# A change to a kernel

A Trainium2 kernel in Tile. Each change is traced through the code before it is run; then its result is given, and at the end why.

## The inputs

From the reference program:

~~~python
D_MODEL = 1024
BATCH = 1
SEQ = 256
DEPTH = 1
N_MIXERS = 2
EPS = 1e-6
ATT_Q_HEADS = 16
ATT_KV_HEADS = 4
ATT_GROUP = ATT_Q_HEADS // ATT_KV_HEADS
ATT_HEAD_DIM = 64
WINDOW = 128
ATT_BLOCK = 128
REL_BUCKETS = 32
REL_MAX_DIST = 128
RET_HEADS = 4
RET_QK_DIM = D_MODEL // RET_HEADS
RET_V_DIM = 2 * RET_QK_DIM
RET_CHUNK = 128
ROPE_BASE = 10000.0
FFN_HIDDEN = -(-8 * D_MODEL // (3 * 256)) * 256
DEPTH_2 = 2
GRID_W = 64
CTX_LEN = 256
LN_EPS = 1e-5
HEAD_DIM = 64
N_HEADS_A = D_MODEL // (2 * HEAD_DIM)
V_DIM = 2 * HEAD_DIM
QK_W = N_HEADS_A * 2 * HEAD_DIM
V_W = N_HEADS_A * V_DIM
ATTN_OUT = V_W
ATTN_SCALE = HEAD_DIM ** -0.5
Q_BLOCK = 128
ROPE_AXIS_PAIRS = HEAD_DIM // 4
CHUNK = 128
SGU_GROUPS = 4
SGU_W = D_MODEL // 2
SGU_GC = SGU_W // SGU_GROUPS
AB_IN = 2 * QK_W + V_W + 2 * SGU_W
AB_OUT = ATTN_OUT + SGU_W
AB_SPLITS = [QK_W, 2 * QK_W, 2 * QK_W + V_W, 2 * QK_W + V_W + SGU_W]
POOL_WINDOWS = (2, 4, 8, 16)
N_POOL_GROUPS = len(POOL_WINDOWS)
P_HEADS = 8
def setup_inputs(seed=0):
    out = dict(first_inputs(seed))
    for name, value in second_inputs(seed + 1).items():
        if name != "x":
            out[name + "_2"] = value
    return out
def setup_inputs(seed=0):
    import zlib
    import numpy as np
    out = dict(_drawn_inputs(seed))
    spreads = {}
    factors = {'att_sink': 64.0,
     'mix_norm_pre': 3.535,
     'mix_norm_post': 2.702,
     'ffn_norm_post': 3.246,
     'ada_b_2': 2.995,
     'diff_lam_2': 5.476,
     'diff_norm_g_2': 23.652,
     'sgu_ln_g_2': 22.225,
     'sgu_ln_b_2': 45.488,
     'sgu_b_2': 7.431,
     'pool_scale_2': 4.878}
    for name, (base, spread) in spreads.items():
        noise = np.random.default_rng([zlib.crc32(name.encode()), seed]).standard_normal(out[name].shape)
        drawn = base * np.exp(spread * noise) if base else spread * noise
        out[name] = __import__('jax').numpy.asarray(drawn.astype(out[name].dtype))
    for name, factor in factors.items():
        out[name] = (out[name] * factor).astype(out[name].dtype)
    return out
~~~

## The kernel

This version passes the check below. Parts that the changes do not touch are left out, as marked.

~~~python
import math
from contextlib import ExitStack
import numpy as np
import concourse.bass as bass
import concourse.tile as tile
from concourse import mybir
from concourse._compat import with_exitstack
F32 = mybir.dt.float32
F32R = mybir.dt.float32r
F16 = mybir.dt.float16
I32 = mybir.dt.int32
U32 = mybir.dt.uint32
AF = mybir.ActivationFunctionType
OP = mybir.AluOpType
AX = mybir.AxisListType.X
P = 128
D = 1024
KD = 8
NTOK = 256
FFT = 22
EPS = 1e-6
LN_EPS = 1e-5
ALPHA = 4.0 ** 0.25
LAM_INIT = 0.8 - 0.6 * math.exp(-0.3 * 0)
NEG = -3.0e38
GSC = 16384.0
PAIRS = [(a, 16 // (a + 1)) for a in range(16)]
NCAND = sum(n for _, n in PAIRS)
C_MPRE, C_MPOST, C_FPRE, C_FPOST = 0, 8, 16, 24
# ... lines 30 to 36 stand in the diff
class _Weights:
    def __init__(self, plan, load, split):
        self.plan, self.load, self.split = plan, load, split
        self.raw, self.parts = {}, {}
        self.loaded = self.done = self.used = 0
    def load_to(self, n):
        while self.loaded < min(n, len(self.plan)):
            self.raw[self.loaded] = self.load(self.plan[self.loaded][1])
            self.loaded += 1
    def split_to(self, n):
        while self.done < min(n, len(self.plan)):
            self.load_to(self.done + 1)
            r = self.raw.pop(self.done)
            self.parts[self.done] = self.split(r, self.plan[self.done][2])
            self.done += 1
            self.load_to(self.done + LOOK)
    def ahead(self, n):
        self.split_to(self.used + n)
    def use(self, key, look=LOOK):
        assert self.plan[self.used][0] == key, (self.plan[self.used][0], key)
        self.split_to(self.used + 1 + look)
        w = self.parts.pop(self.used)
# ... lines 59 to 66 stand in the diff
    for g in AB_ORDER:
        p += [(("ab", g, k), t["ab_in"][g, k], "pool" if g == AB_ORDER[-1] else None) for k in range(4)]
    p += [(("abo", k), t["ab_out"][k], BIG[AB_OUT_ORDER.index(k) % 2] if k in AB_OUT_ORDER[-TAIL:] else None) for k in AB_OUT_ORDER]
    for li in range(2):
        if li == 1:
            p += [(("pi", k), t["pool_in"][k], "pool" if k == 0 else None) for k in range(8)]
            p += [(("pg", k), t["pool_grp"][k], "big") for k in range(2)]
            p += [(("po", k), t["pool_out"][k], BIG[k % 2] if k >= 8 - TAIL else None) for k in range(8)]
        p += [(("wn", li, k), t["wn"][li, k], "pool" if k == 0 else None) for k in range(8)]
        p += [(("wq", li, g), t["wq"][li, g - 8], "pool" if g in Q_POOL else None) for g in range(8, 16)]
# ... lines 77 to 84 left out
O_TAIL = 2
BIG = ("big", "big")
AB_PUMPS = (1,) * 7 + (0,)
KEEP = 2
ADA_AT = 36
AB_ORDER = (2, 0, 6, 7, 3, 4, 5, 1)
# ... lines 91 to 95 left out
def tile_two_blocks(ctx: ExitStack, tc: tile.TileContext, t: dict, taps=None):
# ... lines 97 to 99 left out
    const = ctx.enter_context(tc.tile_pool(name="const", bufs=1))
# ... lines 101 to 103 left out
    p_lo = ctx.enter_context(tc.tile_pool(name="lo", bufs=3))
    p_h = ctx.enter_context(tc.tile_pool(name="hT", bufs=1))
    p_big = ctx.enter_context(tc.tile_pool(name="big", bufs=7))
    p_s1 = ctx.enter_context(tc.tile_pool(name="s1", bufs=5))
# ... lines 108 to 110 left out
    ps_mm = ctx.enter_context(tc.tile_pool(name="mm", bufs=8, space=bass.MemoryType.PSUM))
    p_dr = ctx.enter_context(tc.tile_pool(name="dr", bufs=1, space=bass.MemoryType.DRAM))
    ctx.enter_context(tc.manual_schedule())
    adma = nc.scalar.dma_start
    vec, act, pool, pe, dma = nc.vector, nc.scalar, nc.gpsimd, nc.tensor, nc.sync.dma_start
    def tap(name, src, view=None):
        if name in taps:
            dma(out=taps[name] if view is None else view(taps[name]), in_=src)
    def tap_acc(name, acc):
        if name in taps:
            for i in range(4):
                y = s1(512)
                vec.tensor_copy(out=y, in_=acc[i])
                tap(name, y, lambda a, i=i: a[i // 2 * P:i // 2 * P + P, i % 2 * 512:i % 2 * 512 + 512])
    def mm(shape):
        n = int(np.prod(shape[1:]))
        v = ps_mm.tile([P, 512], F32, tag="mm", name="mm")[:, 0:n]
        return v.rearrange("p (a b) -> p a b", b=shape[2]) if len(shape) == 3 else v
# ... lines 129 to 131 left out
    def s1(n=256, dt=F32):
        return p_s1.tile([P, 512], dt, tag="s1", name="s1")[:, 0:n]
# ... lines 134 to 137 left out
    def big(dt=F32):
        return p_big.tile([P, 4096], dt, tag="big", name="big")
    def big_T(dt, n=16):
        b = big(dt).rearrange("p (k n) -> p k n", n=NTOK)
# ... lines 142 to 147 left out
    def load(src):
        r = p_raw.tile([P, 1024], F32, tag="raw", name="raw")
        dma(out=r, in_=src)
        return r
    def hilo(src, hi, lo, eng=None):
        act.activation(out=hi, in_=src, func=AF.Copy)
        (eng or vec).tensor_tensor(out=lo, in0=src, in1=hi.bitcast(F32), op=OP.subtract)
    spare = []
    def split(r, eng):
        if eng and "big" in eng:
            if not spare:
                b = big(F32R).rearrange("p (z c) -> p z c", z=4)
                spare.extend([(b[:, 0], b[:, 1]), (b[:, 2], b[:, 3])])
            hi, lo = spare.pop(0)
        else:
            hi = p_hi.tile([P, 1024], F32R, tag="hi", name="hi")
            lo = p_lo.tile([P, 1024], F32R, tag="lo", name="lo")
        hilo(r, hi, lo, pool if eng and "pool" in eng else vec)
        return hi, lo
    W = _Weights(_plan(t), load, split)
    def mm3(out, parts):
        n = len(parts)
        for i, (sh, sl, mh, ml) in enumerate(parts):
# ... lines 171 to 173 left out
    def gemm_t(out, w, hT):
        wh, wl = [x.rearrange("p (k c) -> p k c", c=P) for x in w]
        mm3(out, [(wh[:, k, :], wl[:, k, :], hT[0][:, k, :], hT[1][:, k, :]) for k in range(KD)])
    def gemm_n(acc, sT, w, first, last, halves=(0, 1)):
        (sh, sl), (wh, wl) = sT, w
        cs = [slice(c * 512, c * 512 + 512) for c in range(2)]
        for hf in halves:
            o = acc[hf * 2:hf * 2 + 2]
            tk = slice(hf * P, hf * P + P)
            for c in range(2):
                pe.matmul(o[c], lhsT=sh[:, tk], rhs=wh[:, cs[c]], start=first, stop=False)
# ... lines 185 to 192 left out
    def gemm_rows(acc, sTs, keys, first=True, pumps=0, tail=2):
        n = len(sTs)
        for k in range(n - tail):
            gemm_n(acc, sTs[k], W.use(keys[k], ramp(n - k, tail)), first and k == 0, False)
            pump(pumps)
        return [(sTs[k], W.use(keys[k], ramp(n - k, tail))) for k in range(n - tail, n)]
    def gemm_tail(acc, tail, hf):
        tk = slice(hf * P, hf * P + P)
        for c in range(2):
            cs = slice(c * 512, c * 512 + 512)
            for i, ((sh, sl), (wh, wl)) in enumerate(tail):
# ... lines 204 to 209 left out
    def fill(budget):
        credit[0] = min(credit[0] + budget, 4.0) if fill_q else 0.0
        while fill_q and credit[0] > 0:
            c, f = fill_q.pop(0)
            f()
            credit[0] -= c
    def fill_all():
        while fill_q:
            fill_q.pop(0)[1]()
    pending = []
    def pump(n):
        while n > 0 and pending:
            try:
                next(pending[0])
                n -= 1
            except StopIteration:
                pending.pop(0)
    def drain():
        pump(10 ** 6)
    mods = [const.tile([P, 48], F32, name=f"mod{i}") for i in range(4)]
    def ada(w, row, mod, bcol, chunks, group=8, loaded=None, also=None):
        chunks = list(chunks)
        nxt = None if loaded else load(w[chunks[0]])
        for i, j in enumerate(chunks):
            if loaded:
                r = loaded[i]
            else:
                r = nxt
                if i + 1 < len(chunks):
                    nxt = load(w[chunks[i + 1]])
            todo = [(r, row, mod)]
            if also:
                todo.insert(0, (also[2], *also[:2]))
            for o, c, m in todo:
                vec.scalar_tensor_tensor(out=o, in0=r, scalar=1.0, in1=c, op0=OP.mult, op1=OP.mult,
                                         accum_out=m[:, j:j + 1])
                if m is not mod:
                    yield
            if j % group == group - 1:
# ... lines 249 to 254 stand in the diff
        return row
    def row_of(col8):
        b = mm([P, P])[0:8, :]
        pe.transpose(b, col8, ident)
        o = s1(P)[0:8, :]
        act.activation(out=o, in_=b, func=AF.Copy)
        d = p_dr.tile([8, P], F32, tag="row", name="row")
        dma(out=d, in_=o)
        return row_dma(d[:, :].rearrange("a b -> (a b)").unsqueeze(0))
    def row_pe(col8):
        out = t4()
        for q in range(2):
            b = mm([P, 4, P])
            for i in range(4):
                pe.matmul(b[:, i, :], lhsT=col8[:, q * 4 + i:q * 4 + i + 1].to_broadcast([P, P]), rhs=ident,
                          start=True, stop=True)
            act.activation(out=out[:, q * 512:q * 512 + 512], in_=b.rearrange("p a b -> p (a b)"), func=AF.Copy)
        return out
    def row_dma(src):
        r = t4()
        dma(out=r, in_=src.partition_broadcast(P))
# ... lines 276 to 278 left out
        vec.tensor_tensor(out=o, in0=a, in1=b, op=OP.mult)
        return o
    def fold(sc, sh, g=None, b=None):
        s = c8()
        if g is None:
            vec.tensor_scalar(out=s, in0=sc, scalar1=1.0, scalar2=None, op0=OP.add)
            return s, sh
        vec.scalar_tensor_tensor(out=s, in0=sc, scalar=1.0, in1=g, op0=OP.add, op1=OP.mult)
# ... lines 287 to 289 left out
        vec.scalar_tensor_tensor(out=o, in0=sc, scalar=1.0, in1=b, op0=OP.add, op1=OP.mult)
        vec.tensor_tensor(out=o, in0=o, in1=sh, op=OP.add)
        return s, o
    def ln_fold(li, mod):
        o = li * 16
        return fold(mod[:, 32:40], mod[:, 24:32], cols[:, C_LNG + o:C_LNG + o + 8], cols[:, C_LNB + o:C_LNB + o + 8])
    def T_banks(qs=range(4)):
        return {q: mm([P, 2, NTOK]) for q in qs}
    def T_half(bs, src, hf):
        for q, b in bs.items():
            for i in range(2):
                dc = q * 2 + i
                pe.transpose(b[:, i, hf * P:hf * P + P], src[:, hf, dc * P:dc * P + P], ident)
    def T_out(bs, sc, sh, dst, tapname=None, on_vec=(1, 3)):
        for q, b in bs.items():
            f = s1(512).rearrange("p (a b) -> p a b", b=NTOK)
            for i in range(2):
                dc = q * 2 + i
                a, o = sc[:, dc:dc + 1], sh[:, dc:dc + 1]
                if q in on_vec:
                    vec.tensor_scalar(out=f[:, i, :], in0=b[:, i, :], scalar1=a, scalar2=o, op0=OP.mult, op1=OP.add)
# ... lines 311 to 315 left out
    def T_part(bs, fs, q, hf, sc, sh, dst, e1, e2, e3):
        f, tk = fs[q].rearrange("p (a b) -> p a b", b=NTOK), slice(hf * P, hf * P + P)
        for i in range(2):
            a, o = sc[:, q * 2 + i:q * 2 + i + 1], sh[:, q * 2 + i:q * 2 + i + 1]
            if e1 is act:
                act.activation(out=f[:, i, tk], in_=bs[q][:, i, tk], func=AF.Identity, scale=a, bias=o)
            elif e1:
                e1.tensor_scalar(out=f[:, i, tk], in0=bs[q][:, i, tk], scalar1=a, scalar2=o, op0=OP.mult, op1=OP.add)
        hi, lo = [d[:, 2 * q:2 * q + 2, tk] for d in dst]
        if e2:
            e2.activation(out=hi, in_=f[:, :, tk], func=AF.Copy)
        if e3:
            e3.tensor_tensor(out=lo, in0=f[:, :, tk], in1=hi.bitcast(F32), op=OP.subtract)
    def rsqrt(out, var, eps, mul=1.0):
        n = out.shape[-1]
        v = sm(n)
        vec.tensor_scalar(out=v, in0=var, scalar1=mul, scalar2=eps, op0=OP.mult, op1=OP.add)
        pool.tensor_tensor(out=out, in0=v, in1=mhalf[:, 0:n], op=OP.pow)
    def rms_scale(chunks):
        ss = sm(2)
        for i in range(2):
            act.activation(out=s1(512), in_=chunks[i], func=AF.Square, scale=D ** -0.5, accum_out=ss[:, i:i + 1])
        v = sm(1)
        vec.scalar_tensor_tensor(out=v, in0=ss[:, 0:1], scalar=EPS, in1=ss[:, 1:2], op0=OP.add, op1=OP.add)
# ... lines 340 to 342 left out
    def rms_mul(src, dst, hf, r):
        c, d = [chunks_of(z)[hf * 2:hf * 2 + 2] for z in (src, dst)]
        act.activation(out=d[0], in_=c[0], func=AF.Copy, scale=r)
        vec.tensor_scalar(out=d[1], in0=c[1], scalar1=r, scalar2=None, op0=OP.mult)
    def rms_half(src, dst, hf):
        rms_mul(src, dst, hf, rms_scale(chunks_of(src)[hf * 2:hf * 2 + 2]))
    def rms_rows(acc, row, hf):
        r = rms_scale(acc[hf * 2:hf * 2 + 2])
        y = [s1(512) for _ in range(2)]
# ... lines 352 to 354 left out
    def rms_residual(yr, X, hf):
        y, r = yr
        for i, x in enumerate(chunks_of(X)[hf * 2:hf * 2 + 2]):
            vec.scalar_tensor_tensor(out=x, in0=y[i], scalar=r, in1=x, op0=OP.mult, op1=OP.add)
# ... lines 359 to 365 left out
        vec.bn_aggr(out=mv, in_=st_[:, 0:k, :])
# ... lines 367 to 369 left out
    def ln_acc(acc, grow, X, i, stats):
        x, c = chunks_of(X)[i], i % 2
        tmp = s1(512)
        vec.tensor_tensor(out=tmp, in0=acc[i], in1=grow[:, c * 512:c * 512 + 512], op=OP.mult)
        vec.scalar_tensor_tensor(out=x, in0=x, scalar=ALPHA, in1=tmp, op0=OP.mult, op1=OP.add)
        vec.bn_stats(out=stats[:, c, :], in_=x)
    def ln_scale(stats):
        mv, r = sm(2), sm(1)
        vec.bn_aggr(out=mv, in_=stats)
# ... lines 379 to 382 left out
        vec.scalar_tensor_tensor(out=nb, in0=mu, scalar=-1.0, in1=r, op0=OP.mult, op1=OP.mult)
        return r, nb
    def ln_norm(X, n, i, rn, eng):
        x, o, (r, nb) = chunks_of(X)[i], chunks_of(n)[i], rn
        if eng is act:
            act.activation(out=o, in_=x, func=AF.Identity, scale=r, bias=nb)
        else:
            eng.tensor_scalar(out=o, in0=x, scalar1=r, scalar2=nb, op0=OP.mult, op1=OP.add)
    def new_stats():
        return p_c8.tile([P, 2, 6], F32, tag="st", name="st")
    def T_last(bs, fs, out):
        for q, e in ((0, (act, None, None)), (1, (vec, None, None)), (0, (None, act, vec)), (1, (None, act, None)),
                     (3, (vec, None, None)), (1, (None, None, vec)), (2, (act, act, vec)), (3, (None, act, vec))):
            T_part(bs, fs, q, 1, *out, *e)
    def T_room():
        b = big()
        return [b[:, 512 * q:512 * q + 512] for q in range(4)]
    def ln_last(acc, tail, grow, X, n, lgrow, lbrow, store):
        st_ = [new_stats() for _ in range(2)]
        xc, nn = chunks_of(X), chunks_of(n)
        def aff(i, eng, part):
            row = (lgrow, lbrow)[part][:, i % 2 * 512:i % 2 * 512 + 512]
            eng.tensor_tensor(out=xc[i], in0=(nn, xc)[part][i], in1=row, op=(OP.mult, OP.add)[part])
            if part:
# ... lines 407 to 424 left out
        for i in (2, 3):
            s = slice(i % 2 * 512, i % 2 * 512 + 512)
            vec.scalar_tensor_tensor(out=xc[i], in0=nn[i], scalar=r, in1=lbrow[:, s], op0=OP.mult, op1=OP.add)
            store(i, xc[i])
    def ln_residual(acc, tail, grow, X, n, out, mid=None):
        st_ = [new_stats() for _ in range(2)]
# ... lines 431 to 437 left out
        bs = T_banks()
# ... lines 439 to 441 left out
        fs = T_room()
        T_part(bs, fs, 0, 0, *out, act, act, pool)
        ln_acc(acc, grow, X, 3, st_[1])
        q1 = ln_scale(st_[1])
        T_part(bs, fs, 1, 0, *out, act, act, pool)
        T_part(bs, fs, 2, 0, *out, vec, None, None)
# ... lines 448 to 450 left out
        T_part(bs, fs, 3, 0, *out, vec, None, None)
        T_part(bs, fs, 2, 0, *out, None, act, pool)
        T_part(bs, fs, 3, 0, *out, None, act, pool)
# ... lines 454 to 456 left out
        T_last(bs, fs, out)
        if mid:
            mid(1)
    def affine(X, n, lgrow, lbrow, engines):
        for i, (xc, nn) in enumerate(zip(chunks_of(X), chunks_of(n))):
# ... lines 462 to 464 left out
            e.tensor_tensor(out=xc, in0=xc, in1=lbrow[:, s], op=OP.add)
    cols = const.tile([P, NCOLS], F32, name="cols")
    kst = const.tile([P, NK], F32, name="kst")
    xn = big().rearrange("p (z s d) -> p z s d", z=2, s=2)
    X, N = xn[:, 0], xn[:, 1]
    xspill = p_dr.tile([NTOK, D], F32, name="xspill")
    gspill = p_dr.tile([P, NTOK // 8, P, 8], F32, name="gspill")
    crow = t4()
    rb = const.tile([32, 16], F32, name="rb")
    sink = const.tile([P, 16], F32, name="sink")
    oh = t4(512)
    msk = t4(512)
# ... lines 477 to 515 stand in the diff
    kT = B2[:, 2048:2560].rearrange("p (j n) -> p j n", n=NTOK)
    vR = B2[:, 2560:3072].rearrange("p (s c) -> p s c", c=NTOK)
    kv = B2[:, 3072:4096].rearrange("p (s c) -> p s c", c=512)
# ... lines 519 to 539 stand in the diff
            k = k2 * 2 + kk
            w = slice(kk * 512, kk * 512 + 512)
            for hf in range(2):
                tk = slice(hf * P, hf * P + P)
# ... lines 544 to 561 stand in the diff
        if i:
            W.load_to(W.used + 2)
        dma(out=biases[i], in_=bass.AP(tensor=bt.tensor, offset=bt.offset + 8 * i * 512,
                                       ap=[[1, P], [512, 8], [1, 384]]))
    def q_tile(j):
        b = mm([P, NTOK])
        gemm_t(b, W.use(("q", j), 1), hT)
        act.activation(out=qT[:, j, :], in_=b, func=AF.Copy, scale=0.125)
    for hf in range(2):
        act.activation(out=kv[:, hf, :], in_=acc[hf], func=AF.Copy)
    q_tile(0)
    b = mm([P, 2, NTOK])
    for j in range(2):
        for hf in range(2):
            pe.matmul(b[:, j, (1 - hf) * P:(2 - hf) * P], lhsT=kv[:, hf, j * P:j * P + P], rhs=rev, start=True, stop=True)
    act.activation(out=kT, in_=b, func=AF.Copy)
    b = mm([P, 2, NTOK])
# ... lines 579 to 585 stand in the diff
    st = {}
    def a_scores(u):
        j, par = divmod(u, 2)
        kt, g = j // 4, j % 4
        head = (2 * kt + par) * 4 + g
        pr = slice(64 * par, 64 * par + 64)
        sk = sink[:, head:head + 1]
        b = mm([P, 2, NTOK])
        for hf in range(2):
            pe.matmul(b[:, hf, :], lhsT=qT[pr, j, hf * P:hf * P + P], rhs=kT[pr, kt, :], start=True, stop=True)
        lg = s1(512).rearrange("p (s q) -> p s q", q=NTOK)
        for hf in range(2):
            vec.tensor_tensor(out=lg[:, hf, :], in0=b[:, hf, :],
                              in1=biases[head // 8][:, head % 8, P * hf:P * hf + NTOK], op=OP.add)
        m = sm(2)
        vec.tensor_reduce(out=m, in_=lg, axis=AX, op=OP.max)
        nm = sm(2)
        vec.tensor_scalar(out=nm, in0=m, scalar1=sk, scalar2=-1.0, op0=OP.max, op1=OP.mult)
        st["l", u] = lg, nm, sk
    def a_exp(u):
        lg, nm, sk = st.pop(("l", u))
        dn = sm(4)
        for hf in range(2):
# ... lines 609 to 612 left out
    def a_norm(u):
        lg, dn = st.pop(("e", u))
        rc = sm(2)
        vec.tensor_tensor(out=rc, in0=dn[:, 0:2], in1=dn[:, 2:4], op=OP.add)
        vec.reciprocal(out=rc, in_=rc)
        vec.tensor_scalar(out=lg[:, 0, :], in0=lg[:, 0, :], scalar1=rc[:, 0:1], scalar2=None, op0=OP.mult)
        act.activation(out=lg[:, 1, :], in_=lg[:, 1, :], func=AF.Copy, scale=rc[:, 1:2])
        st["p", u] = lg
    def a_transpose(u):
        lg = st.pop(("p", u))
        b = mm([P, 2, NTOK])
        for s in range(2):
            for hf in range(2):
                pe.transpose(b[:, s, hf * P:hf * P + P], lg[:, hf, s * P:s * P + P], ident)
        pT = pT_buf[u % 8]
        act.activation(out=pT, in_=b, func=AF.Copy)
        st["t", u] = pT
    def a_values(u):
        j, par = divmod(u, 2)
        pT = st.pop(("t", u))
        if par == 0:
            st["o", j] = mm([P, NTOK])
        o = st["o", j]
        kvh = 2 * (j // 4) + par
        for s in range(2):
            pe.matmul(o[64 * par:64 * par + 64, :], lhsT=vR[:, s, kvh * 64:kvh * 64 + 64], rhs=pT[:, s, :],
                      start=(s == 0), stop=(s == 1))
    def a_out(j):
        hilo(st.pop(("o", j)), oTh[:, j, :], oTl[:, j, :])
    acc_o = []
    def o_tile(k):
        if k == 0:
# ... lines 645 to 654 stand in the diff
            a_norm(u - 2)
        if u < 16:
            a_scores(u)
# ... lines 658 to 663 stand in the diff
            a_values(u - 4)
        if u < 16:
            a_exp(u)
        if u % 2 == 0 and u // 2 + 1 < 8:
# ... lines 668 to 674 stand in the diff
    gemm_tail(acc, tail, 0)
    y0 = rms_rows(acc, prow, 0)
    drain()
    s2c, b2c = fold(mod1[:, 32:40], mod1[:, 24:32], cols[:, C_FPRE:C_FPRE + 8])
    rms_residual(y0, X, 0)
    gemm_tail(acc, tail, 1)
    y1 = rms_rows(acc, prow, 1)
    rx = rms_scale(chunks_of(X)[0:2])
    rms_residual(y1, X, 1)
    bs = T_banks()
    hT = hT_tiles()
# ... lines 686 to 688 left out
    out, fs = (s2c, b2c, hT), T_room()
    T_part(bs, fs, 0, 0, *out, act, act, pool)
    T_part(bs, fs, 2, 0, *out, vec, None, None)
    rms_mul(X, N, 1, rx)
    T_part(bs, fs, 1, 0, *out, act, act, pool)
    T_part(bs, fs, 3, 0, *out, vec, None, None)
    T_part(bs, fs, 2, 0, *out, None, act, pool)
    T_part(bs, fs, 3, 0, *out, None, act, pool)
    T_half(bs, N, 1)
    T_last(bs, fs, out)
    W.ahead(2)
    cT = big_T(F32R, 8)
    CB = big()
# ... lines 702 to 704 left out
    dma(out=ccrow, in_=t["c_ctx"].partition_broadcast(P))
    dma(out=crow2, in_=t["c_2"].partition_broadcast(P))
    for hf in range(2):
        dma(out=N[:, hf, :], in_=t["ctx"][hf * P:hf * P + P, :])
    mod2, mod3, modc = mods[1], mods[2], mods[3]
    pending.append(ada(t["ada2"][0], crow2, mod2, C_AB2, range(0, 16), also=(ccrow, modc, CB[:, 0:1024])))
    pending.append(ada(t["ada1"], crow, mod1, C_AB1, range(40, 48)))
    pending.append(ada(t["ada2"][0], crow2, mod2, C_AB2, range(16, 40)))
# ... lines 713 to 715 left out
    def ff_post(j, b):
        a = s1()
        act.activation(out=a, in_=b[:, 0, :], func=AF.Silu)
        u = s1()
        vec.tensor_tensor(out=u, in0=a, in1=b[:, 1, :], op=OP.mult)
        hilo(u, uT[j][0], uT[j][1])
    prev = None
    for j in range(FFT):
        b = mm([P, 2, NTOK])
        gemm_t(b[:, 0, :], W.use(("fi", j, 0)), hT)
        if j == 0:
            silu_row(ccrow)
            silu_row(crow2)
        if prev is not None:
            ff_post(*prev)
        pump(2 if j < 16 else 1)
        gemm_t(b[:, 1, :], W.use(("fi", j, 1)), hT)
# ... lines 733 to 741 left out
    acc = [mm([P, 512]) for _ in range(4)]
    for k in range(FFT - 4):
        if k == FFT - 6:
            prow = row_of(cmul(mod1[:, 40:48], cols[:, C_FPOST:C_FPOST + 8]))
        gemm_n(acc, uT[k], W.use(("fo", k)), k == 0, False)
        pump(k % 2)
    tail = gemm_rows(acc, uT[-4:], [("fo", k) for k in range(FFT - 4, FFT)], False, 0)
    sc, sh = fold(mod2[:, 8:16], mod2[:, 0:8])
    QB = big()
# ... lines 751 to 753 left out
    kT = big().rearrange("p (h n) -> p h n", n=512)
    vA = big().rearrange("p (s c) -> p s c", c=D)
    lam = const.tile([P, 4], F32, name="lam")
    def rope(o, hf):
        x3 = o.rearrange("p (g z f) -> p g z f", z=2, f=32)
        a, bb = x3[:, :, 0, :], x3[:, :, 1, :]
        cs = cosT[:, hf, 0:32].unsqueeze(1).to_broadcast([P, 8, 32])
        sn = sinT[:, hf, 0:32].unsqueeze(1).to_broadcast([P, 8, 32])
        r = t4(512)
        r3 = r.rearrange("p (g z f) -> p g z f", z=2, f=32)
        tb = s1(512).rearrange("p (z g f) -> p z g f", z=2, f=32)
        vec.tensor_tensor(out=tb[:, 0], in0=bb, in1=sn, op=OP.mult)
        vec.tensor_tensor(out=tb[:, 1], in0=a, in1=sn, op=OP.mult)
        vec.tensor_tensor(out=r3[:, :, 0, :], in0=a, in1=cs, op=OP.mult)
        vec.tensor_tensor(out=r3[:, :, 1, :], in0=bb, in1=cs, op=OP.mult)
        pool.tensor_tensor(out=r3[:, :, 0, :], in0=r3[:, :, 0, :], in1=tb[:, 0], op=OP.subtract)
        pool.tensor_tensor(out=r3[:, :, 1, :], in0=r3[:, :, 1, :], in1=tb[:, 1], op=OP.add)
        return r
    def nat_T(r, dst):
        b = mm([P, 4, P])
        for i in range(4):
            pe.transpose(b[:, i, :], r[:, i * P:i * P + P], ident)
        act.activation(out=dst, in_=b, func=AF.Copy)
    todo = []
    def do_next():
        if todo:
            todo.pop(0)()
    def ab_evac(gidx, o4):
        q4 = gidx % 2 * 4
        q5 = gidx % 2 * 512
        if gidx < 4:
# ... lines 785 to 788 left out
            def ctx_copy(hf):
                rs[2 + hf] = t4(512)
                act.activation(out=rs[2 + hf], in_=o4[2 + hf], func=AF.Copy)
            steps = [lambda: rot(0), lambda: rot(1), lambda: nat_T(rs[0], dst[:, q4:q4 + 4, off:off + P]),
                     lambda: nat_T(rs[1], dst[:, q4:q4 + 4, off + P:off + 2 * P])]
            todo.extend(steps[i] for i in ((0, 2, 1, 3) if gidx == 1 else range(4)))
            if gidx >= 2:
                todo.append(lambda: [ctx_copy(hf) for hf in range(2)])
                todo.append(lambda: [nat_T(rs[2 + hf], dst[:, q4:q4 + 4, hf * P:hf * P + P]) for hf in range(2)])
        elif gidx < 6:
            todo.insert(0, lambda: [act.activation(out=vA[:, (i + 2) % 4, q5:q5 + 512], in_=o4[i], func=AF.Copy)
                                 for i in range(4)])
        else:
            todo.append(lambda: [act.activation(out=(gu if gidx == 6 else gv)[:, hf, :], in_=o4[hf],
                                                func=AF.Gelu_apprx_tanh) for hf in range(2)])
    def ab_group(gidx, pumps=0, lead=0):
# ... lines 805 to 807 left out
        o4 = {i: mm([P, 512]) for i in ((2, 3) if kvg else ())}
        csrc = [(cT, i - 2, o4[i]) for i in o4]
        def tile_mm(k2, w, srcs):
            wh, wl = w
            for (s, hf, o) in srcs:
                tk = slice(hf * P, hf * P + P)
                for kk in range(2):
                    k = k2 * 2 + kk
# ... lines 816 to 820 left out
        for k2 in range(lead):
            ws.append(W.use(("ab", gidx, k2), 1))
            tile_mm(k2, ws[k2], csrc)
            yield
        o4.update({i: mm([P, 512]) for i in range(2)})
        srcs = [(hT, i, o4[i]) for i in range(2)]
        for k2 in range(4):
            if k2 < lead:
                tile_mm(k2, ws[k2], srcs)
            else:
                tile_mm(k2, W.use(("ab", gidx, k2)), csrc + srcs)
            for _ in range(len(o4) // 2):
                do_next()
            pump(int((k2 + 1) * pumps) - int(k2 * pumps))
            if k2 == 3:
                ab_evac(gidx, o4)
            yield
    def lam_prep():
        lamv = t4(256)
        dma(out=lamv, in_=t["diff_lam"].partition_broadcast(P))
        for i in range(2):
            vec.scalar_tensor_tensor(out=s1(64), in0=lamv[:, i * 128:i * 128 + 64], scalar=1.0,
# ... lines 843 to 845 left out
        vec.tensor_tensor(out=lam[:, 2:3], in0=lam[:, 0:1], in1=lam[:, 1:2], op=OP.subtract)
        vec.tensor_scalar(out=lam[:, 3:4], in0=lam[:, 2:3], scalar1=LAM_INIT, scalar2=-1.0, op0=OP.add, op1=OP.mult)
    iota2 = const.tile([P, P, 2], F16, name="iota2")
    cand16 = const.tile([P, 2, 8, 16], F16, name="cand16")
    rank16 = const.tile([P, 16, 16], F16, name="rank16")
    dng = const.tile([P, 1], F32, name="dng")
    vec.tensor_scalar(out=dng, in0=cols[:, C_DNG:C_DNG + 1], scalar1=1.0 - LAM_INIT, scalar2=None, op0=OP.mult)
# ... lines 853 to 857 left out
    def gate_steps():
        sws = s1(512).rearrange("p (g c) -> p g c", c=P)
        dma(out=sws, in_=t["sgu_w"])
        ln = ccrow
        dma(out=ln, in_=t["sgu_ln"].partition_broadcast(P))
        yield
        for hf in range(2):
# ... lines 865 to 867 left out
            vec.tensor_tensor(out=gv[:, hf, :], in0=gv[:, hf, :], in1=ln[:, 512:1024], op=OP.add)
            yield
        for hf in range(2):
            b = mm([P, 4, P])
            for g in range(4):
                pe.matmul(b[:, g, :], lhsT=sws[:, g, :], rhs=gv[:, hf, g * P:g * P + P], start=True, stop=True)
            for g in range(4):
                vec.scalar_tensor_tensor(out=gu[:, hf, g * P:g * P + P], in0=b[:, g, :],
                                         scalar=cols[:, C_SGUB + g:C_SGUB + g + 1],
                                         in1=gu[:, hf, g * P:g * P + P], op0=OP.add, op1=OP.mult)
            yield
        for g2 in range(2):
            b = mm([P, 2, NTOK])
            for i in range(2):
                g = g2 * 2 + i
                for hf in range(2):
                    pe.transpose(b[:, i, hf * P:hf * P + P], gu[:, hf, g * P:g * P + P], ident)
            s = slice(4 + g2 * 2, 6 + g2 * 2)
            hilo(b, c1[:, s, :], c1[:, 8 + s.start:8 + s.stop, :])
            yield
    hT = hT_tiles()
    groups = [ab_group(gidx, pumps, 2 * (gidx == AB_ORDER[0])) for gidx, pumps in zip(AB_ORDER, AB_PUMPS)]
# ... lines 890 to 893 left out
    next(groups[0])
    bs = T_banks()
# ... lines 896 to 899 left out
    next(groups[0])
    T_out(bs, sc, sh, hT, "ab_hx")
    for gidx, g in zip(AB_ORDER[:-1], groups):
        for _ in g:
            pass
        if gidx == 7:
            gate = gate_steps()
            todo.extend([lambda: next(gate, None)] * 7)
        if gidx == 4:
            lam_prep()
            iota_f = t4(512)
            dma(out=iota_f, in_=t["iota"])
    vec.tensor_copy(out=cand16.rearrange("p z j k -> p (z j) k"), in_=cand_c[:, 0:16].unsqueeze(2).to_broadcast([P, 16, 16]))
    vec.tensor_copy(out=rank16, in_=cand_c[:, 16:32].unsqueeze(2).to_broadcast([P, 16, 16]))
    vec.tensor_copy(out=iota2, in_=iota_f.rearrange("p (i n) -> p i n", n=4)[:, :, 0:2])
# ... lines 915 to 918 left out
        h, hf = divmod(u, 2)
# ... lines 920 to 930 left out
        vec.tensor_scalar(out=mx, in0=mx, scalar1=-0.125, scalar2=None, op0=OP.mult)
# ... lines 932 to 942 left out
        vec.reciprocal(out=rc, in_=dn)
        vec.tensor_tensor(out=rc[:, 1:2], in0=rc[:, 1:2], in1=lam[:, 3:4], op=OP.mult)
# ... lines 945 to 948 left out
        vec.scalar_tensor_tensor(out=e[0], in0=e[0], scalar=rc[:, 0:1], in1=e[1], op0=OP.mult, op1=OP.add)
# ... lines 950 to 959 left out
        h, hf = divmod(u, 2)
# ... lines 961 to 993 left out
    def at(u, first, step=2, n=8):
# ... lines 995 to 1031 left out
        for _ in range((2, 2, 1, 1, 1, 1)[u - 16] if u >= 16 else 0):
# ... lines 1033 to 1040 left out
    def peer(li, hT, zacc, mod, before_a, ada_next, after):
# ... lines 1042 to 1233 left out
        def a_tile(e):
# ... lines 1235 to 1240 left out
            if e % 2 == 1:
                g, o, b = e // 16, (e % 16) - 1, held.pop("a")
                if g not in A:
                    A[g] = big()
                a_post.append(lambda: act.activation(out=grp(g)[:, o:o + 2, :], in_=b, func=AF.Gelu_apprx_tanh))
        def a_flush():
            while a_post:
                a_post.pop(0)()
        def w_pair(e2, room=None):
            w = grp(e2 // 8)[:, (e2 % 8) * 2:(e2 % 8) * 2 + 2, :]
            if room is None:
                wh, wl = [s1(512, F32R).rearrange("p (a n) -> p a n", n=NTOK) for _ in range(2)]
# ... lines 1253 to 1256 left out
        def v_tile(e, nxt=True):
            if ("w", e // 2) not in held:
                w_pair(e // 2)
            w = W.use(("v", li, e), ramp(P - e, TAIL))
            wh, wl = held["w", e // 2]
            sT = (wh[:, e % 2, :], wl[:, e % 2, :])
            if e % 2 == 1:
                held.pop(("w", e // 2))
            if nxt and e % 2 == 0 and e + 2 < P:
                held_next.append(e // 2 + 1)
            if e < P - TAIL:
                gemm_n(acc, sT, w, e == 0, False)
                if e % 2 == 0 and held_next:
                    w_pair(held_next.pop())
# ... lines 1271 to 1273 left out
            else:
                tail.append((sT, w))
        held_next, tail = [], []
        for k in range(2, 8):
            gemm_n(zacc, (hT[0][:, k, :], hT[1][:, k, :]), W.use(("wn", li, k)), False, k == 7)
        for i, (c, e) in enumerate(zip(chunks_of(nat), (act, vec, act, vec))):
            if e is act:
                act.activation(out=c, in_=zacc[i], func=AF.Copy)
# ... lines 1282 to 1299 left out
        for e in range(1, 112):
# ... lines 1301 to 1305 left out
            if ada_next is not None and e >= ADA_AT:
                if e == ADA_AT:
                    pending.append(ada_next())
                pump(e % 4 == 1 if fill_q else 1)
        a_flush()
        acc = [mm([P, 512]) for _ in range(4)]
# ... lines 1312 to 1314 left out
        for e in range(112, 128):
            a_tile(e)
            pump(e % 2)
# ... lines 1318 to 1320 left out
        for e in range(16, 64):
            g_next(e)
            v_tile(e)
            pump(e % 3 == 0)
        for e in range(64, 128):
            if e == 96:
                xn = big().rearrange("p (z s d) -> p z s d", z=2, s=2)
                dma(out=xn[:, 0], in_=xspill.rearrange("(s p) d -> p s d", p=P))
# ... lines 1329 to 1334 left out
            if e < 112:
                pump(e % 3 == 0)
        return acc, xn, grow, tail, out
    def early_rows(key, hT):
        zacc, held = [], []
        def rows(hf):
            if hf == 0:
                held.extend(W.use(key(k), 1 - k) for k in range(2))
                zacc.extend(mm([P, 512]) for _ in range(4))
            for k in range(2):
                gemm_n(zacc, (hT()[0][:, k, :], hT()[1][:, k, :]), held[k], k == 0, False, (hf,))
        return zacc, rows
    def layer_tail(li, acc, tail, grow, scsh, mod, xn, after, ada_next=None):
        X, n = xn[:, 0], xn[:, 1]
        rows = [row_dma(t[z][2 * li:2 * li + 1, :]) for z in ("ln_g", "ln_b")]
        hT = hT_tiles()
        zacc, q_in = early_rows(lambda k: ("wn", li, k), lambda: hT)
        ln_residual(acc, tail, grow, X, n, (*scsh, hT), q_in)
        W.ahead(2)
        def before_a():
            affine(X, n, *rows, [pool] * 4)
            dma(out=xspill.rearrange("(s p) d -> p s d", p=P), in_=X)
        acc, xn, grow, tail, out = peer(li, hT, zacc, mod, before_a, ada_next, after)
# ... lines 1358 to 1363 left out
    def crow_next():
        row = row_dma(t["c_2"])
        silu_row(row)
        yield from ada(t["ada2"][0], row, mod2, C_AB2, range(40, 48))
        yield from ada(t["ada2"][1], row, mod3, C_AB2 + 48, range(0, 48))
    hT = {}
    zacc, pool_in = early_rows(lambda k: ("pi", k), lambda: hT)
    def to_pool():
        o, o2 = C_LNG + 8, C_LNB + 8
        sc, sh = fold(mod3[:, 8:16], mod3[:, 0:8], cols[:, o:o + 8], cols[:, o2:o2 + 8])
        hT.update(enumerate(hT_tiles()))
        return (sc, sh, hT.values()), pool_in
    xn, rows = layer_tail(0, acc, tail, grow, scsh, mod2, xn, to_pool, crow_next)
    X, N = xn[:, 0], xn[:, 1]
    W.ahead(2)
    PB = big()
    band = PB[:, 0:2048].rearrange("p (s g n) -> p s g n", g=4, n=NTOK)
    dma(out=band, in_=t["band"])
# ... lines 1382 to 1386 left out
    tail = gemm_rows(acc, [(hT[0][:, k, :], hT[1][:, k, :]) for k in range(2, 8)], [("pi", k) for k in range(2, 8)],
# ... lines 1388 to 1391 left out
    act.activation(out=zc[0], in_=acc[0], func=AF.Copy)
    vec.tensor_copy(out=zc[1], in_=acc[1])
    mb = [mm([P, 2, NTOK]) for _ in range(4)]
    act.activation(out=zc[2], in_=acc[2], func=AF.Copy)
    vec.tensor_copy(out=zc[3], in_=acc[3])
    W.ahead(5)
# ... lines 1398 to 1407 left out
    def pg_scale(g, b):
        f = s1(512).rearrange("p (a n) -> p a n", n=NTOK)
        for et in range(2):
            sc = cols[:, C_PSC + g * 2 + et:C_PSC + g * 2 + et + 1]
            if g % 2:
                vec.tensor_scalar(out=f[:, et, :], in0=b[:, et, :], scalar1=sc, scalar2=None, op0=OP.mult)
            else:
                act.activation(out=f[:, et, :], in_=b[:, et, :], func=AF.Copy, scale=sc)
        return g, f
    for q in range(2):
        wh, wl = [x.rearrange("p (g k e) -> p g k e", k=2, e=NTOK) for x in W.use(("pg", q), 1 - q)]
        for gg in range(2):
            g = q * 2 + gg
            b = mm([P, 2, NTOK])
# ... lines 1422 to 1425 left out
            gb.append((g, b))
# ... lines 1427 to 1429 left out
    acc = [mm([P, 512]) for _ in range(4)]
    tail = gemm_rows(acc, [(gTh[:, k, :], gTl[:, k, :]) for k in range(8)], [("po", k) for k in range(8)], tail=TAIL)
    def store(i, x):
        dma(out=t["out"][i // 2 * P:i // 2 * P + P, i % 2 * 512:i % 2 * 512 + 512], in_=x)
# ... lines 1434 to 1440 left out
def _shape_constants():
# ... lines 1442 to 1448 left out
    ang = np.concatenate([row[:, None] * inv, col[:, None] * inv], axis=-1).astype(f)
# ... lines 1450 to 1452 left out
    first = np.cumsum([0] + [n for _, n in PAIRS[:8]])
    kst[:, K_CAND:K_CAND + 8] = first[1:]
    kst[:, K_CAND + 8:K_CAND + 16] = np.diff(first)
# ... lines 1456 to 1462 left out
    for g, w in enumerate((2, 4, 8, 16)):
        for i in range(NTOK):
            lo, hi = max(i - w // 2, 0), min(i + w - w // 2, NTOK)
            band[g, lo:hi, i] = f(1.0) / f(hi - lo)
            band[g, i, i] -= 1.0
    band = band.reshape(4, 2, P, NTOK).transpose(2, 1, 0, 3)
    iota = np.tile(np.repeat(np.arange(P), 4).astype(f), (P, 1))
    return {"iota": iota, "kst": kst, "relhot": relhot, "band": band}
def _layout(i):
    def tT(w, n):
        return w.reshape(KD, P, n, P).transpose(2, 1, 0, 3).reshape(n, P, 1024)
    def colv(v):
        return v.reshape(-1, P).T
    out = dict(_shape_constants())
    out["x"] = i["x"][0]
    out["c"], out["c_2"], out["c_ctx"] = i["c"], i["c_2"], i["c_ctx_2"][None]
# ... lines 1479 to 1488 stand in the diff
    out["att_q"] = tT(wqkv[:, :1024].reshape(D, 16, 64)[:, order].reshape(D, 1024), 8)
    out["att_kv"] = wqkv[:, 1024:].reshape(4, 2, P, 512).transpose(0, 2, 1, 3).reshape(4, P, 1024)
    out["att_o"] = i["att_w_o"][0].reshape(16, 64, D)[order].reshape(8, P, D)
    out["ffn_in"] = tT(i["ffn_w_in"][0], 2 * FFT)
    out["ffn_out"] = i["ffn_w_out"][0].reshape(FFT, P, D)
    out["ab_in"] = i["ab_w_in_2"][0].reshape(4, 2, P, 8, 512).transpose(3, 0, 2, 1, 4).reshape(8, 4, P, 1024)
    out["ab_out"] = i["ab_w_out_2"][0].reshape(12, P, D)
    out["diff_lam"] = i["diff_lam_2"].reshape(1, 256)
    out["sgu_ln"] = np.concatenate([i["sgu_ln_g_2"], i["sgu_ln_b_2"]], axis=1)
    out["sgu_w"] = i["sgu_w_2"][0].transpose(2, 0, 1)
    out["ln_g"] = i["ln_g_2"].reshape(4, D)
    out["ln_b"] = i["ln_b_2"].reshape(4, D)
    out["pool_in"] = i["pool_w_in_2"][0].reshape(8, P, D)
    out["pool_grp"] = i["pool_w_grp_2"][0].reshape(2, 2, 2, P, 256).transpose(0, 3, 1, 2, 4).reshape(2, P, 1024)
    out["pool_out"] = i["pool_w_out_2"][0].reshape(8, P, D)
    out["wn"] = i["peer_wq_2"][:, :, :1024].reshape(2, 8, P, 1024)
    out["wq"] = np.stack([tT(w[:, 1024:], 8) for w in i["peer_wq_2"]])
    out["keys"] = i["peer_keys_2"].reshape(2, 16, P, P).transpose(0, 3, 1, 2).reshape(2, P, 2048)
    out["u"] = i["peer_u_2"].reshape(2, P, P, KD, P).transpose(0, 1, 4, 3, 2).reshape(2, P, P, 1024)
    out["v"] = i["peer_v_2"].reshape(2, P, P, D)
    return {k: np.ascontiguousarray(v) for k, v in out.items()}
def kernel(**inputs):
# ... lines 1511 to 1521 left out
    return r.results[0]["out_0_dram"].reshape(1, NTOK, D)
~~~

## The check

Each version is built for the chip and then run in the instruction-level simulator with its race detector on. The run must end, and the outputs must be finite and agree with the reference within bounds. A version can fail by a data race, a semaphore race, a deadlock, NaN or inf, wrong values, a read of memory that it has not written, or a refusal by the build. The simulator fills memory that was never written with NaN and refuses most reads of bytes that still belong to an earlier tile. Tile gives a tile its slot at its first write; tiles of one tag take their slots in the order in which the code first writes them, while other ready work may be reordered; a deadlock over slots is found when the kernel is built.

## Change 1, to the kernel above

~~~diff
--- before.py
+++ after.py
@@ -30,7 +30,8 @@
 C_AB1, C_AB2 = 32, 80
 C_LNG, C_LNB = 176, 208
 C_DNG, C_SGUB, C_PSC = 240, 241, 245
-NCOLS = 253
+C_CC = 253
+NCOLS = C_CC + 8
 K_ID, K_REV, K_COS, K_SIN, K_CAND = 0, 128, 256, 384, 512
 NK = 512 + 64
 LOOK = 2
@@ -59,8 +60,8 @@
         self.used += 1
         return w
 def _plan(t):
-    p = [(("q", j), t["att_q"][j], "pool") for j in range(8)]
-    p += [(("o", k), t["att_o"][k], ("big", "big pool")[k % 2] if k >= 8 - O_TAIL else "pool" if k % 2 else None) for k in range(8)]
+    p = [(("q", j), t["att_q"][j], None) for j in range(8)]
+    p += [(("o", k), t["att_o"][k], "big" if k >= 8 - O_TAIL else None) for k in range(8)]
     for j in range(FFT):
         p += [(("fi", j, z), t["ffn_in"][z * FFT + j], "pool" if j + z == 0 or z == 1 else None) for z in range(2)]
     p += [(("fo", k), t["ffn_out"][k], None) for k in range(FFT)]
@@ -249,6 +250,35 @@
                 s = slice(j - group + 1, j + 1)
                 for o, c, m in todo:
                     vec.tensor_tensor(out=m[:, s], in0=m[:, s], in1=cols[:, bcol + s.start:bcol + s.stop], op=OP.add)
+            yield
+    def ada_pe(groups, pieces=None):
+        todo = [(g, q) for g in groups for q in range(4)]
+        nxt = None if pieces else load(t["ada1n"][todo[0]])
+        for i, (g, q) in enumerate(todo):
+            if pieces:
+                r = pieces[i]
+            else:
+                r = nxt
+                nxt = load(t["ada1n"][todo[i + 1]]) if i + 1 < len(todo) else None
+            r = r.rearrange("p (z h n) -> p z h n", z=2, h=2)
+            if q == 0:
+                b = mm([P, 512])
+            for z in range(2):
+                c = cols[:, C_CC + 2 * q + z:C_CC + 2 * q + z + 1].to_broadcast([P, 32])
+                for h in range(2):
+                    o = 64 * z + 32 * h
+                    pe.matmul(b[o:o + 32, 0:256], lhsT=c, rhs=r[:, z, h, :], start=q == 0, stop=q == 3)
+            if q < 3:
+                yield
+                continue
+            f = s1(256)
+            act.activation(out=f, in_=b[:, 0:256], func=AF.Copy)
+            yield
+            o = b[:, 256:260].rearrange("p (h a) -> p h a", a=2)
+            for a in range(2):
+                pe.matmul(o[:, :, a], lhsT=f[:, a * P:a * P + P], rhs=strips, start=True, stop=True)
+            vec.tensor_tensor(out=mods[0][:, g * 4:g * 4 + 4], in0=b[:, 256:260],
+                              in1=cols[:, C_AB1 + g * 4:C_AB1 + g * 4 + 4], op=OP.add)
             yield
     def silu_row(row):
         act.activation(out=row, in_=row, func=AF.Silu)
@@ -477,39 +507,44 @@
     btab = p_dr.tile([16, 512], F32, name="btab")
     for s in range(2):
         dma(out=X[:, s, :], in_=t["x"][s * P:s * P + P, :])
+    dma(out=cols[:, 0:C_AB2], in_=t["cols"][:, 0:C_AB2])
+    dma(out=cols[:, C_CC:NCOLS], in_=t["cols"][:, C_CC:NCOLS])
     dma(out=kst[:, 0:256], in_=t["kst"][:, 0:256])
-    dma(out=crow, in_=t["c"].partition_broadcast(P))
     dma(out=rb, in_=t["rel_bias"])
     dma(out=oh[0:32, :], in_=t["relhot"][0:32, :])
     dma(out=msk[0:16, :], in_=t["relhot"][32:48, :])
-    dma(out=cols[:, 0:C_AB2], in_=t["cols"][:, 0:C_AB2])
-    order, early, kvw = [], [], big()
-    for q in range(4):
+    early, kvw = [], big()
+    for i, g in enumerate((2, 0, 3, 1)):
         a = big().rearrange("p (c k) -> p c k", c=4)
-        for i, j in enumerate((8 + 2 * q, 2 * q)):
-            dma(out=a[:, 2 * i:2 * i + 2, :], in_=t["ada1"][j:j + 2].rearrange("c p k -> p c k"))
-            order += [j, j + 1]
-        early += [a[:, i, :] for i in range(4)]
-        dma(out=kvw[:, q * 1024:q * 1024 + 1024], in_=t["att_kv"][q])
+        for q in range(4):
+            dma(out=a[:, q, :], in_=t["ada1n"][g, q])
+            early.append(a[:, q, :])
+        if i % 2:
+            for q in range(i - 1, i + 1):
+                dma(out=kvw[:, q * 1024:q * 1024 + 1024], in_=t["att_kv"][q])
     W.load_to(W.used + 2)
     dma(out=sink, in_=t["sink"].partition_broadcast(P))
+    dma(out=crow, in_=t["c"].partition_broadcast(P))
     mhalf = const.tile([P, 2], F32, name="mhalf")
     vec.memset(mhalf, -0.5)
     mod1 = mods[0]
-    first = ada(t["ada1"], crow, mod1, C_AB1, order, 2, early)
+    act.activation(out=cols[:, C_CC:NCOLS], in_=cols[:, C_CC:NCOLS], func=AF.Silu)
     ident = kst[:, K_ID:K_ID + P]
     rev = kst[:, K_REV:K_REV + P]
     cosT = kst[:, K_COS:K_COS + P].rearrange("p (s f) -> p s f", s=2)
     sinT = kst[:, K_SIN:K_SIN + P].rearrange("p (s f) -> p s f", s=2)
     cand_c = kst[:, K_CAND:K_CAND + 32]
+    strips = const.tile([P, 2], F32, name="strips")
+    vec.tensor_tensor(out=strips, in0=ident[:, 0:64:32], in1=ident[:, 64:128:32], op=OP.add)
+    first = ada_pe((2, 0, 3, 1), early)
     bs = T_banks()
+    b = mm([P, 512])
+    pe.matmul(b[0:16, :], lhsT=rb, rhs=oh[0:32, :], start=True, stop=True)
+    vec.tensor_tensor(out=msk[0:16, :], in0=b[0:16, :], in1=msk[0:16, :], op=OP.add)
+    adma(out=btab, in_=msk[0:16, :])
     for hf in range(2):
         rms_half(X, N, hf)
         T_half(bs, N, hf)
-        if hf == 0:
-            silu_row(crow)
-    b = mm([P, 512])
-    pe.matmul(b[0:16, :], lhsT=rb, rhs=oh[0:32, :], start=True, stop=True)
     hT = hT_tiles()
     B2 = big()
     qT = B2[:, 0:2048].rearrange("p (j n) -> p j n", n=NTOK)
@@ -519,21 +554,10 @@
     acc = [mm([P, 512]) for _ in range(2)]
     s1c = const.tile([P, 8], F32, name="s1c")
     kvs, fs = {}, {}
-    def kv_prep(k2):
-        j = k2 * 2
-        kvs[k2] = split(kvw[:, k2 * 1024:k2 * 1024 + 1024], "pool")
-        for i in range(4):
-            if i == 2 and k2:
-                kv_T(k2 - 1, None, vec)
-                kv_mm(k2 - 1)
-            next(first)
-        vec.scalar_tensor_tensor(out=s1c[:, j:j + 2], in0=mod1[:, 8 + j:10 + j], scalar=1.0,
-                                 in1=cols[:, C_MPRE + j:C_MPRE + j + 2], op0=OP.add, op1=OP.mult)
-    def kv_T(k2, eng, lo):
-        if eng:
-            fs[k2] = s1(512)
+    def kv_T(k2):
+        fs[k2] = s1(512)
         for hf in range(2):
-            T_part(bs, fs, k2, hf, s1c, mod1[:, 0:8], hT, eng, eng, lo)
+            T_part(bs, fs, k2, hf, s1c, mod1[:, 0:8], hT, vec if hf else act, act, vec)
     def kv_mm(k2):
         wh, wl = kvs[k2]
         for kk in range(2):
@@ -544,18 +568,25 @@
                 pe.matmul(acc[hf], lhsT=hT[0][:, k, tk], rhs=wh[:, w], start=(k == 0), stop=False)
                 pe.matmul(acc[hf], lhsT=hT[0][:, k, tk], rhs=wl[:, w], start=False, stop=False)
                 pe.matmul(acc[hf], lhsT=hT[1][:, k, tk], rhs=wh[:, w], start=False, stop=(k == 7))
-    for k2 in range(4):
-        kv_prep(k2)
-        if k2 == 1:
-            vec.tensor_tensor(out=msk[0:16, :], in0=b[0:16, :], in1=msk[0:16, :], op=OP.add)
-            adma(out=btab, in_=msk[0:16, :])
-        kv_T(k2, act, None)
-    W.ahead(0)
-    kv_T(3, None, vec)
+    def ada_steps(n):
+        for _ in range(n):
+            next(first)
+    for part in range(2):
+        ada_steps(10 if part == 0 else 7)
+        j = part * 4
+        vec.scalar_tensor_tensor(out=s1c[:, j:j + 4], in0=mod1[:, 8 + j:12 + j], scalar=1.0,
+                                 in1=cols[:, C_MPRE + j:C_MPRE + j + 4], op0=OP.add, op1=OP.mult)
+        for k2 in range(part * 2, part * 2 + 2):
+            kvs[k2] = split(kvw[:, k2 * 1024:k2 * 1024 + 1024], None)
+            kv_T(k2)
+        for k2 in range(part * 2, part * 2 + 2):
+            if part == 0:
+                ada_steps(2 - k2)
+            kv_mm(k2)
+    silu_row(crow)
     W.ahead(2)
-    kv_mm(3)
     dma(out=kst[:, 256:], in_=t["kst"][:, 256:])
-    dma(out=cols[:, C_AB2:], in_=t["cols"][:, C_AB2:])
+    dma(out=cols[:, C_AB2:C_CC], in_=t["cols"][:, C_AB2:C_CC])
     biases = [big()[:, 0:8 * 384].rearrange("p (h k) -> p h k", k=384) for _ in range(2)]
     bt = btab[:, :]
     for i in range(2):
@@ -579,7 +610,7 @@
     for hf in range(2):
         pe.matmul(b[:, 1 - hf, :], lhsT=rev, rhs=kv[:, hf, 256:512], start=True, stop=True)
     act.activation(out=vR, in_=b, func=AF.Copy)
-    pending.append(ada(t["ada1"], crow, mod1, C_AB1, range(16, 36)))
+    pending.append(ada_pe(range(4, 10)))
     oTh, oTl = big_T(F32R, 8)
     pT_all = big()
     pT_buf = [pT_all[:, 512 * i:512 * i + 512].rearrange("p (s q) -> p s q", q=NTOK) for i in range(8)]
@@ -645,10 +676,6 @@
             acc_o.extend(mm([P, 512]) for _ in range(4))
         gemm_n(acc_o, (oTh[:, k, :], oTl[:, k, :]), W.use(("o", k), 2), k == 0, False)
     for u in range(16 + 6):
-        if u == 10:
-            late = big().rearrange("p (c k) -> p c k", c=4)
-            dma(out=late[:, 0:4, :], in_=t["ada1"][36:40].rearrange("c p k -> p c k"))
-            pending.append(ada(t["ada1"], crow, mod1, C_AB1, range(36, 40), loaded=[late[:, i, :] for i in range(4)]))
         if u == 12:
             prow_c = cmul(mod1[:, 16:24], cols[:, C_MPOST:C_MPOST + 8])
         if 0 <= u - 2 < 16:
@@ -658,6 +685,7 @@
         if u >= 6 and u % 2 == 0 and (u - 6) // 2 < 8:
             a_out((u - 6) // 2)
         W.ahead(2 if u % 2 else 0)
+        pump(1)
         if 0 <= u - 3 < 16:
             a_transpose(u - 3)
         if 0 <= u - 4 < 16:
@@ -668,7 +696,7 @@
             q_tile(u // 2 + 1)
         if 16 <= u < 22:
             o_tile(u - 16)
-        pump((u > 1) + (u > 16))
+        pump(1)
     acc = acc_o
     prow = row_pe(prow_c)
     tail = gemm_rows(acc, [(oTh[:, k, :], oTl[:, k, :]) for k in range(6, 8)], [("o", k) for k in range(6, 8)], False, tail=O_TAIL)
@@ -1479,10 +1507,11 @@
     out["ctx"] = i["ctx_2"][0]
     out["cols"] = np.concatenate(
         [colv(i[k]) for k in ("mix_norm_pre", "mix_norm_post", "ffn_norm_pre", "ffn_norm_post", "ada_b", "ada_b_2",
-                              "ln_g_2", "ln_b_2", "diff_norm_g_2", "sgu_b_2", "pool_scale_2")], axis=1)
+                              "ln_g_2", "ln_b_2", "diff_norm_g_2", "sgu_b_2", "pool_scale_2", "c")], axis=1)
     out["rel_bias"] = i["rel_bias"]
     out["sink"] = i["att_sink"]
     out["ada1"] = i["ada_w"][0].T.reshape(48, P, D)
+    out["ada1n"] = i["ada_w"][0][:, :5120].reshape(4, 2, P, 10, 512).transpose(3, 0, 2, 1, 4).reshape(10, 4, P, 1024)
     out["ada2"] = i["ada_w_2"].transpose(0, 2, 1).reshape(2, 48, P, D)
     order = [(2 * kt + par) * 4 + g for kt in range(2) for g in range(4) for par in range(2)]
     wqkv = i["att_w_qkv"][0]
~~~

### Trace

1. The diff, hunk by hunk.
 - Constants: `C_CC = 253`, `NCOLS` 253 to 261, so `cols` gains 32 bytes per partition.
 - `_plan`: the "q" and odd "o" splits move from gpsimd to vector; "o" 6 and 7 still use "big".
 - New `ada_pe`: one "mm" bank per group, one `s1` tile, `strips`, "raw" loads, writes `mods[0]`.
 - Startup: DMA order, `early` from `ada1n`, Silu on `cols[:, 253:261]`, `strips`, relative-bias matmul moved up, `silu_row(crow)` moved down.
 - kv phase: `kv_prep` removed, two parts with `ada_steps`, and `T_part` on other engines.
 - Attention: `pending` gets `ada_pe(range(4, 10))`; `late` is gone; `pump(1)` twice per `u`.
 - Host: "c" is appended to `cols`; `ada1n` is added.

2. Column count. The columns are 32 norms, 48 + 96 biases (176), 32 + 32 (240), 1 (241), 4 (245), 8 (253), then 1024/128 = 8 for "c", giving 261. `colv` puts `c[128k+p]` at column k. DMAs cover 0:80, 253:261 and later 80:253. Early reads are `C_MPRE` 0..7, `C_AB1` 32..47 and `C_CC`, all in the first two DMAs. The late DMA does not overlap the Silu result. Closed.

3. Does `ada1n` match the products? `reshape(4, 2, P, 10, 512).transpose(3, 0, 2, 1, 4)` gives [g, q, p, z, n]: input row 256q+128z+p, output column 512g+n. The lhsT column is `C_CC + 2 * q + z`, holding c[256q+128z+p]. It matches. With `h=2`, n = 256h + n'. Output rows `o = 64 * z + 32 * h` are four disjoint quadrants at 0, 32, 64, 96, each 32 identical rows.

4. Do the `start` flags of one bank clear one another? At q=0 each of the four matmuls has `start=True`. The Trainium skill's PSUM page puts the zero region at the bank times the quadrants written, so the clear at quadrant 2 leaves quadrant 0's bits alone. For q=1..3 start is False and each quadrant accumulates. All four use the full K=128 row range, so the row-tile collision does not apply. The clears do not meet.

5. Is an output at partition 96 with M=32 legal? The TensorE page names 0/32/64/96 for column tiles and reports a 16-tile 4×4 packing measured. lhsT is a step-0 broadcast [P,32], a form `row_pe` already hands to `pe.matmul`. Operands are F32 in SBUF, N=256, output fp32. Nothing illegal is visible; the builder's own base-partition assert is not printed and stays a small residue.

6. Second stage. `strips` column h is ident column 32h plus ident column 64+32h, so it is 1 at rows 32h and 64+32h. The matmul with `lhsT=f[:, a*P:a*P+P]` yields, at output row m, f[32h, 128a+m] + f[64+32h, 128a+m]: z=0 plus z=1. All of `f` was written from quadrants that were all written. The view `(h a)` puts it at column 2h+a, and modulation chunk 4g+2h+a is output column 512g+256h+128a+m. It matches `mods[0][:, g * 4:g * 4 + 4]`.
 The a=1 matmul's `start=True` clears bits, not data, so columns 256 and 258 survive. The earlier accumulators in columns 0:256 were already copied to `f`, on which these matmuls depend. The addition has one PSUM input. Correct values.

7. Generator counts. Yields per group are three at q=0..2, one after the copy, one after the addition: 5. Part 0 takes 10: groups 2 and 0 give mod 8..11 and 0..3. The s1c write `j=0` reads `mod1[:, 8:12]`; `kv_T(0)` and `kv_T(1)` read shifts 0..3. Then `ada_steps(2)` and `ada_steps(1)` make 13, and 7 more make 20: groups 3 and 1 give 12..15 and 4..7. Part 1 reads `mod1[:, 12:16]` and shifts 4..7. The 20th `next` ends at a yield, so StopIteration is not raised. `early` has 16 pieces in the same group order. Closed.

8. Attention pumps. Six groups need 30 steps; pumps number 2 per `u`. At `u == 12`, 24 have run, and groups 4 and 5 (mod 16..23) needed 10, so `prow_c` reads finished columns. The 30th is at the end of u=14. `drain()` precedes the read of `mod1[:, 32:40]`. Columns 40..47 still come from `ada(t["ada1"], crow, ...)`, queued after `silu_row(crow)`. No column is missed.

9. PSUM slots, 8 of "mm". Startup: the relative-bias bank is first written and then read by vector before the transposes. Then `bs` 4, one ada bank and `acc` 2: 7. Group 3's bank is open over `kv_mm(0)`, still 7. `bs[0]` and `bs[1]` get their last reads before `kv_mm(0)`, so it is fewer in fact. Attention before u=16: scores, transpose, values, q tile, ada, at most 5. From u=16 `acc_o` adds 4, but ada ended at u=14. No slot cycle.

10. `s1` has 5 slots, and this is tighter. At `a_scores(u)` the live `lg` are u, u-1, u-2, u-3, because `a_transpose(u-3)` comes later. The new `f` is a fifth. Step 4 falls on pumps 4, 9, 14, 19, 24, 29. Pump 9 is the first of u=4: lg 4, 3, 2, 1 plus `f` = 5, fits. Pump 4 is the last of u=1: lg 0 and 1 and `f`, then lg 2. Pump 14 is the last of u=6: lg 6, 5, 4 and `f`, then `a_scores(7)` makes 5, and the next pump reads `f`. Never 6 from the printed lines; the body of `a_exp` (609 to 612) is left out, though it passes `lg` on as st["e", u]. Closed on what is printed.

11. Other pools.
 - "raw": `r` and `nxt` plus the weights' two, the same pattern as `ada`, which also loads the next before consuming the current.
 - "lo": two live per part, against three when the old code split ahead of `kv_mm(3)`.
 - "big": xn, four pieces and kvw are 6; `B2` and the biases are first written after the pieces' last reads. In attention `late` is gone, so demand falls.
 - `t4`: `crow`, `oh`, `msk` are the same three in another order.
 - Const growth is some tens of bytes; the full total cannot be formed.

12. Moved accesses. `msk` goes matmul, vector add, `adma` to `btab`, and the `biases` DMA reads it much later under tracked dependences. `strips` reads `ident`, loaded by the `kst` 0:256 DMA. `T_part` now mixes ACT (hf 0) and vector (hf 1) on one bank; the Trainium skill calls such a pair a collision, but Tile orders same-bank pairs of two engines in a tensor. The hi copy is on ACT before the vector subtract of both hf. `hT` is fully written for a k2 before its `kv_mm`.

13. Weighing. No fault was found. The riskiest new access is the four-quadrant accumulation into one bank, closed by the per-quadrant zero region and `o = 64 * z + 32 * h`; next is the exact fit of five `s1` tiles, closed by the pump that reads `f` before another `lg` is written. Residues are the partition-96 output in the builder and the unseen space total. The forecast is a pass.

Verdict before the run: it passes the check (chance of passing: 85 in 100).

### Result

The version passed the check. It also gave the right result on a Trainium2 chip.

## Why change 1 passed

A near version read memory that it had not written, or went out of bounds:

~~~text
RuntimeError: Attempt to read data for sbuf tensor mod0_95 (id: 6) accessed memory that's uninitialized
~~~

From that version to this one (the hunks that bear on the fault; 2 others are left out):

~~~diff
--- before.py
+++ after.py
@@ -255,15 +255,4 @@
         todo = [(g, q) for g in groups for q in range(4)]
         nxt = None if pieces else load(t["ada1n"][todo[0]])
-        done = []
-        def finish(g, b):
-            f = s1(256)
-            act.activation(out=f, in_=b[:, 0:256], func=AF.Copy)
-            def columns():
-                o = b[:, 256:260].rearrange("p (h a) -> p h a", a=2)
-                for a in range(2):
-                    pe.matmul(o[:, :, a], lhsT=f[:, a * P:a * P + P], rhs=strips, start=True, stop=True)
-                vec.tensor_tensor(out=mods[0][:, g * 4:g * 4 + 4], in0=b[:, 256:260],
-                                  in1=cols[:, C_AB1 + g * 4:C_AB1 + g * 4 + 4], op=OP.add)
-            done.append(columns)
         for i, (g, q) in enumerate(todo):
             if pieces:
@@ -280,12 +269,16 @@
                     o = 64 * z + 32 * h
                     pe.matmul(b[o:o + 32, 0:256], lhsT=c, rhs=r[:, z, h, :], start=q == 0, stop=q == 3)
-            while done:
-                done.pop()()
-            if q == 3:
-                finish(g, b)
+            if q < 3:
+                yield
+                continue
+            f = s1(256)
+            act.activation(out=f, in_=b[:, 0:256], func=AF.Copy)
             yield
-        yield
-        while done:
-            done.pop()()
+            o = b[:, 256:260].rearrange("p (h a) -> p h a", a=2)
+            for a in range(2):
+                pe.matmul(o[:, :, a], lhsT=f[:, a * P:a * P + P], rhs=strips, start=True, stop=True)
+            vec.tensor_tensor(out=mods[0][:, g * 4:g * 4 + 4], in0=b[:, 256:260],
+                              in1=cols[:, C_AB1 + g * 4:C_AB1 + g * 4 + 4], op=OP.add)
+            yield
     def silu_row(row):
         act.activation(out=row, in_=row, func=AF.Silu)
@@ -576,9 +569,9 @@
                 pe.matmul(acc[hf], lhsT=hT[0][:, k, tk], rhs=wl[:, w], start=False, stop=False)
                 pe.matmul(acc[hf], lhsT=hT[1][:, k, tk], rhs=wh[:, w], start=False, stop=(k == 7))
-    for i in range(4):
-        next(first)
+    def ada_steps(n):
+        for _ in range(n):
+            next(first)
     for part in range(2):
-        for i in range(5):
-            next(first, None)
+        ada_steps(10 if part == 0 else 7)
         j = part * 4
         vec.scalar_tensor_tensor(out=s1c[:, j:j + 4], in0=mod1[:, 8 + j:12 + j], scalar=1.0,
@@ -587,8 +580,7 @@
             kvs[k2] = split(kvw[:, k2 * 1024:k2 * 1024 + 1024], None)
             kv_T(k2)
-        if part == 0:
-            for i in range(3):
-                next(first)
         for k2 in range(part * 2, part * 2 + 2):
+            if part == 0:
+                ada_steps(2 - k2)
             kv_mm(k2)
     silu_row(crow)
~~~

The easiest place to break is the count of steps that startup takes from `ada_pe`, because nothing links it to the columns read next.

Each group yields five times, the last after the `vec.tensor_tensor` that writes `mods[0]`. Order `(2, 0, 3, 1)` finishes `mod1` columns 8:12 at step 5, 0:4 at 10, 12:16 at 15 and 4:8 at 20. `ada_steps(10 if part == 0 else 7)` plus `ada_steps(2 - k2)` gives 10 before `kv_T(0)` and 20 before `kv_T(2)`, so `mod1[:, 0:8]` is written before `T_part` reads its columns.

The near version held the finishing matmuls and the add back in `done`. Groups were completed at steps 5, 9, 13 and, after a lone `yield` behind the loop, 18. Startup took 4 + 5 + 3 + 5 = 17. Columns 4:8 therefore had no writer before `kv_T(2)`, and `next(first, None)` raised nothing. The message names `mod0_95` as uninitialized, which fits; that `T_part` with shift columns 4 and up is the reader is likely, since the message names no instruction.

The deciding rule comes from the message and the stated check: most reads of memory never written, this one of `mod0_95` among them, are refused. The step counts come from the code. The accumulation in four quadrants rests on the skill's PSUM page: `first_mm` clears only the quadrants written.

The trace in hindsight. Step 7 decided it: 5 yields per group, 13 steps by the end of part 0, 20 in all, with the last group's add inside the 20th. That is exactly the count the near version missed by one. Steps 4 and 6 closed the flag and index risks.

Step 5 left the builder's view of an output starting at partition 96 open; the build and the chip run settle it for this version. The unseen space total of step 11 is settled too. Step 10 relied on the left-out part of `a_exp`, and step 11 on the left-out sizes of the pools behind "raw" and `t4`; the pass shows only that no slot cycle or refusal arises.

To carry over. When a generator's work is interleaved by hand-counted `next` calls, list which step performs each write and compare it with the steps taken before each read; work deferred past the last yield needs one more step, and `next(first, None)` does not expose a shortfall.
